# A change to a kernel

A Trainium2 kernel in raw Bass. Each change is traced through the code before it is run; then its result is given, and at the end why.

## The inputs

From the reference program:

~~~python
D_MODEL = 1024
BATCH = 1
SEQ = 2048
DEPTH = 1
PL_DIM = 256
MIX_WIDTH = D_MODEL
DIFF_WIDTH = MIX_WIDTH // 2
RWKV_WIDTH = MIX_WIDTH - DIFF_WIDTH
DIFF_HEAD_DIM = 64
DIFF_HEADS = DIFF_WIDTH // (2 * DIFF_HEAD_DIM)
RWKV_HEAD = 64
RWKV_HEADS = RWKV_WIDTH // RWKV_HEAD
D_DECAY_LORA = 64
D_AAA_LORA = 64
D_GATE_LORA = 160
IN_COLS = 3 * DIFF_WIDTH + 3 * RWKV_WIDTH
ROPE_THETA = 10000.0
Q_BLOCK = 128
NORM_EPS = 1e-6
SUBLN_EPS = 1e-5
GN_EPS = 64e-5
N_GROUPS = 4
EXPERTS_PER_GROUP = 8
N_EXPERTS = N_GROUPS * EXPERTS_PER_GROUP
TOP_K = 2
D_EXPERT = 512
MOE_BLOCK = 128
MAX_POS_OFFSET = 1024
kernel_name = "hymba_diffattn_rwkv7_hmoe_block"
~~~

The reference program's inputs, by name, type and shape:

~~~text
x: float32 [1, 2048, 1024]
p: float32 [1, 1, 2048, 256]
positions: int32 [1, 2048]
attn_norm_g: float32 [1, 1024]
w_in: float32 [1, 1024, 3072]
q_norm_g: float32 [1, 64]
k_norm_g: float32 [1, 64]
lambda_q1: float32 [1, 64]
lambda_k1: float32 [1, 64]
lambda_q2: float32 [1, 64]
lambda_k2: float32 [1, 64]
diff_out_g: float32 [1, 128]
mu_rkv: float32 [1, 3, 512]
mu_wag: float32 [1, 3, 1024]
w0: float32 [1, 512]
w_lora_a: float32 [1, 1024, 64]
w_lora_b: float32 [1, 64, 512]
a0: float32 [1, 512]
a_lora_a: float32 [1, 1024, 64]
a_lora_b: float32 [1, 64, 512]
g_lora_a: float32 [1, 1024, 160]
g_lora_b: float32 [1, 160, 512]
k_k: float32 [1, 512]
k_a: float32 [1, 512]
r_k: float32 [1, 8, 64]
gn_w: float32 [1, 512]
gn_b: float32 [1, 512]
w_out: float32 [1, 1024, 1024]
moe_norm_g: float32 [1, 1024]
w_group: float32 [1, 1024, 4]
w_expert_router: float32 [1, 4, 1024, 8]
w_gate: float32 [1, 32, 1024, 512]
w_up: float32 [1, 32, 1024, 512]
w_down: float32 [1, 32, 512, 1024]
w_pl: float32 [1, 256, 1024]
pl_norm_g: float32 [1, 1024]
pl_gate_norm_g: float32 [1, 1024]
w_pl_gate: float32 [1, 1024, 1024]
~~~

## The kernel

This version passes the check below. Parts that the changes do not touch are left out, as marked.

~~~python
import math
from contextlib import ExitStack, nullcontext
import numpy as np
import concourse.bass as bass
from concourse import mybir
F32 = mybir.dt.float32
I32 = mybir.dt.int32
BF16 = mybir.dt.bfloat16
U32 = mybir.dt.uint32
ALU = mybir.AluOpType
ACT = mybir.ActivationFunctionType
AX = mybir.AxisListType
P = 128
SEQ, D = 2048, 1024
# ... lines 15 to 17 left out
RW = 512
# ... lines 19 to 21 left out
DH = 64
# ... lines 23 to 25 left out
BANK = 512
# ... lines 27 to 33 left out
def phase_project(nc, t, ident):
# ... lines 35 to 47 left out
    Z = {key: n for n, key in enumerate(order)}
    NAMES = (("zr",), ("q", "k"), ("v",), ("zk", "zv"))
    BANKS = 4
    def by_scalar(key):
        return key[0] in ("g", "q") or (key[0] == "v" and key[1] % 2 == 0)
    ACT_EV = {key: n + 1 for n, key in enumerate(k for k in order if by_scalar(k))}
    DVE_EV = {key: n + 1 for n, key in enumerate(k for k in order if not by_scalar(k))}
# ... lines 55 to 59 left out
    with ExitStack() as ctx:
# ... lines 61 to 139 left out
        def _(sp):
# ... lines 141 to 221 left out
            sp.wait_ge(ev_dve, DVE_EV[("a", TILES - 1)])
# ... lines 223 to 271 left out
        def _(act):
            def split(n):
# ... lines 274 to 277 left out
                nc.scalar.copy(w_part(c, 0)[:, k, :].bitcast(F32R), landing(n)).then_inc(w_high, 1)
# ... lines 279 to 281 left out
            def raw(i):
# ... lines 283 to 285 left out
                nc.scalar.copy(hT[s][:, 0:4, 0:1], hT[1 - s][:, 0:4, P:P + 1]).then_inc(hTa, 1)
            def high(i):
# ... lines 288 to 292 left out
                nc.scalar.copy(hs[i % 3][:, 0, :, :].bitcast(F32R), hT[i % 2][:, :, 1:P + 1]).then_inc(h_high, 1)
# ... lines 294 to 301 left out
            def evac(key):
# ... lines 303 to 305 left out
                nc.scalar.copy(stage[n % Z_STAGES][:], pZ[:, Z[key] % BANKS, :]).then_inc(ev_act, 1)
                act.wait_ge(ev_act, ACT_EV[key])
                act.sem_inc(staged[n % Z_STAGES], 1)
            def lora_out(i):
                for name in ("w", "a"):
                    n = STAGED[(name, i)]
                    act.wait_ge(ev_dve, DVE_EV[(name, i)])
                    nc.scalar.activation(stage[n % Z_STAGES][:], stage[n % Z_STAGES][:], ACT.Sigmoid).then_inc(staged[n % Z_STAGES], 1)
                evac(("g", i))
            def l1_high_part(i):
# ... lines 316 to 321 left out
                nc.scalar.copy(mid[3][0:3 * G1, :], pLT[0:3 * G1, 3 * P:4 * P]).then_inc(l1_high, 1)
# ... lines 323 to 358 left out
            nc.scalar.activation(cos_t[:], turns, ACT.Sin, bias=half_pi[:], scale=-1.0).then_inc(s_trig, 1)
            def q_turned(i):
                act.wait_ge(qkT_psum, i + 1)
                act.wait_ge(qT_out, 16 * i)
                nc.scalar.copy(qkT[:, 0:4, :], pT[:, 0, :].rearrange("p (k n) -> p k n", k=4)).then_inc(qkTa, 1)
            for i in range(TILES):
# ... lines 365 to 368 left out
                nc.scalar.copy(qk[s][:, 0:BANK], pZ[:, Z[("q", i)] % BANKS, :]).then_inc(ev_act, 1)
                act.wait_ge(ev_act, ACT_EV[("q", i)])
                act.wait_ge(ev_dve, DVE_EV[("k", i)])
# ... lines 372 to 385 left out
        def _(dve):
            def split(n):
# ... lines 388 to 390 left out
                nc.vector.tensor_tensor(part(1), landing(n), part(0), ALU.subtract).then_inc(w_low, 1)
# ... lines 392 to 401 left out
            def low(i):
                dve.wait_ge(h_high, i + 1)
                part = lambda k: hs[i % 3][:, k, :, :].bitcast(F32R)
                nc.vector.tensor_tensor(part(1), hT[i % 2][:, :, 1:P + 1], part(0), ALU.subtract).then_inc(h_low, 1)
            def evac(key):
# ... lines 407 to 409 left out
                bank = pZ[:, Z[key] % BANKS, :]
                if key[0] in ("w", "a"):
                    nc.vector.tensor_tensor(stage[n % Z_STAGES][:], bank, bias[:, ("w", "a").index(key[0]), :], ALU.add).then_inc(ev_dve, 1)
                else:
                    nc.vector.tensor_copy(stage[n % Z_STAGES][:], bank).then_inc(ev_dve, 1)
                    dve.wait_ge(ev_dve, DVE_EV[key])
                    dve.sem_inc(staged[n % Z_STAGES], 1)
            def evac_mixed(name, i):
                now, past = STAGED[(name, i)], STAGED[(name + "_past", i)]
                bank = pZ[:, Z[(name, i)] % BANKS, :]
# ... lines 420 to 424 left out
                nc.vector.tensor_tensor(stage[now % Z_STAGES][:], bank, stage[past % Z_STAGES][:], ALU.subtract).then_inc(ev_dve, 1)
                dve.wait_ge(ev_dve, DVE_EV[(name, i)])
                dve.sem_inc(staged[past % Z_STAGES], 1)
                dve.sem_inc(staged[now % Z_STAGES], 1)
            def mix_lora():
# ... lines 430 to 435 left out
                nc.vector.tensor_tensor(wl[:, :, 0, :], wl[:, :, 0, :], wl[:, :, 1, :], ALU.subtract).then_inc(s_wl_rdy, 1)
# ... lines 437 to 456 left out
            def l1_low_part(i):
# ... lines 458 to 461 left out
                nc.vector.tensor_tensor(mid[3][G1:2 * G1, :], pLT[G1:2 * G1, 3 * P:4 * P], mid[3][G1:2 * G1, :], ALU.subtract).then_inc(l1T_sb, 1)
            def split_out():
# ... lines 464 to 468 left out
                nc.vector.tensor_tensor(g1_pack[r, :], g1_raw[r, :], g1_pack[r, :], ALU.subtract).then_inc(lw_low, 1)
# ... lines 470 to 505 left out
            def rotate(i):
                s, h = i % 2, DH // 2
                q3 = qn[s].rearrange("p (g d) -> p g d", d=DH)
                dve.wait_ge(ev_act, ACT_EV[("q", i)])
# ... lines 510 to 519 left out
                nc.vector.tensor_reduce(qss[:], qsq[:], AX.X, ALU.add).then_inc(qss_done, 1)
# ... lines 521 to 527 left out
                nc.vector.tensor_tensor(q3, q3, qrs[:].unsqueeze(2).broadcast_to([P, 16, DH]), ALU.mult).then_inc(rot_done, 1)
            for i in range(TILES):
                dve.wait_ge(z_done, Z[("k", i)] + 1)
                nc.vector.tensor_copy(qk[i % 2][:, BANK:D], pZ[:, Z[("k", i)] % BANKS, :]).then_inc(ev_dve, 1)
                dve.wait_ge(ev_dve, DVE_EV[("k", i)])
# ... lines 533 to 547 left out
        def _(pe):
# ... lines 549 to 555 left out
            def free_bank(key):
                n = Z[key] - BANKS
                if n >= 0:
                    if by_scalar(order[n]):
                        pe.wait_ge(ev_act, ACT_EV[order[n]])
                    else:
                        pe.wait_ge(ev_dve, DVE_EV[order[n]])
                return pZ[:, Z[key] % BANKS, :]
            def chunk(p, i, name, c):
                m = p * TILES + i
                bank = free_bank((name, i))
# ... lines 567 to 658 left out
def phase_attention(nc, t, ident, ahead, spent=()):
# ... lines 660 to 681 left out
    with ExitStack() as ctx:
# ... lines 683 to 720 left out
        def _(sp):
# ... lines 722 to 736 left out
            def load_ahead(i, n):
                name, src = (("sig", t["lo"][0]), ("a", t["lo"][1]), ("z", t["zn"]), ("rkv", t["zr"]))[n]
                sp.dma_start(ahead[name][i][:], src[i * P:(i + 1) * P, :]).then_inc(ahead["z_in"][i], 16)
# ... lines 740 to 743 left out
            for g in range(G):
# ... lines 745 to 748 left out
                if g == G // 2 + 8:
                    load_params()
                    for i in range(2):
                        sp.sem_inc(ahead["z_in"][i], Z_IN - 4 * 16)
# ... lines 753 to 757 left out
        def _(pool):
# ... lines 759 to 765 left out
            def first_sums():
                z, rkv = ahead["z"][0], ahead["rkv"][0]
                pool.wait_ge(ahead["z_in"][0], Z_IN)
# ... lines 769 to 773 left out
                pool.tensor_tensor(ahead["kk0"][:], rkv[:, RW:2 * RW], ahead["k_k"][:], ALU.mult)
# ... lines 775 to 789 left out
        def _(act):
            act.wait_ge(lam_s, 1)
            nc.scalar.activation(lexp[:], lsum[:], ACT.Exp).then_inc(lam_e, 1)
# ... lines 793 to 797 left out
            def rescale(g):
                c = CH[g] - 1
                for m in range(2):
                    nc.scalar.activation(fac[g % 2][:, 0:c, m], nmax[g % 2][:, 0:c, m], ACT.Exp,
                                         bias=nmax[g % 2][:, c, m:m + 1], scale=-1.0).then_inc(fac_done, 1)
# ... lines 803 to 808 left out
            def copy_aT(g, u):
# ... lines 810 to 813 left out
                nc.scalar.copy(aT[n % 2][:, 0:U[g][u]], pT[:, 0:U[g][u]]).then_inc(Tc_done, 1)
            def take_o(g):
# ... lines 816 to 818 left out
                nc.scalar.activation(o_n[g % 4][:], pO[:], ACT.Copy, scale=rden[g % 4][:, 0:1]).then_inc(on_done, 1)
# ... lines 820 to 836 left out
        def _(dve):
# ... lines 838 to 846 left out
            nc.vector.tensor_reduce(lsum[:], lprod[:], AX.X, ALU.add).then_inc(lam_s, 1)
# ... lines 848 to 852 left out
            def maxima(n):
# ... lines 854 to 856 left out
                if c == 0:
                    nc.vector.tensor_reduce(now, scores_of(n, W[g][c]), AX.X, ALU.max, negate=True).then_inc(max_done, 1)
# ... lines 859 to 909 left out
        def _(pe):
            pe.wait_ge(half, 1)
            def scores(n):
# ... lines 913 to 930 left out
                else:
                    mid = WIDE - BANK
                    tail = product(0, BANK, w, not diag)
                    if diag:
                        tail = add(0, mask_h)
                    tail.then_inc(tail_done, 1)
# ... lines 937 to 975 left out
HV = 8
CK = 64
DECAY = math.exp(-0.5)
GN_EPS = 64e-5
LEVELS = (1, 2, 4, 8, 16, 32)
class Events:
    def __init__(self, sem, names):
        self.sem, self.at = sem, {n: k + 1 for k, n in enumerate(names)}
        assert len(self.at) == len(names)
        self.n, self.seen = len(names), 0
    def value(self, name, step):
        return self.nth(self.at[name], step)
    def nth(self, k, step):
        return step * self.n + (self.n + k)
    def in_order(self, name):
        assert self.at[name] == self.seen % self.n + 1, (name, self.seen % self.n)
        self.seen += 1
AB = "ab"
PE_JOBS = ["G3a", "G3b", "G1a", "G1b", "G2a", "G2b",
           "Tr0", "X1a", "X1b", "Wa", "TX1a", "TX1b", "Wb",
           "Tr1", "X2a", "X2b", "MR0", "MR1", "TX2a", "TX2b", "NN0", "NN1", "cum",
           "Tr2", "X3a", "X3b", "S0", "TX3a", "TX3b", "Y0", "S1",
           "Tr3", "X4a", "X4b", "Ya", "Yb", "TX4a", "TX4b", "D",
# ... lines 999 to 1010 stand in the diff
QUARTER = P // 4
Z_IN, ZK_IN = 24 * 16, 8 * 16
CHUNKS = (slice(0, CK), slice(CK, 2 * CK))
# ... lines 1014 to 1019 stand in the diff
    for back, names in ((0, PE_JOBS[:k]), (1, PE_JOBS[k:])):
        same = [other for other in names if bank_of(other) == bank_of(name)]
        if same:
            return same[-1], back
def ahead_inputs(nc, ctx, top):
    sem = lambda n: ctx.enter_context(nc.semaphore(n))
    at = [top + k * KD * BANK * 4 for k in range(2)]
    view = lambda n, cols, k, first: nc.alloc_sbuf_tensor_at(f"{n}{k}", [P, cols], F32, offset=at[k] + first * 4)
    return {"at": at, "z": [view("c_z", 3 * RW, k, 0) for k in range(2)], "rkv": [view("c_rkv", 3 * RW, k, 3 * RW) for k in range(2)],
            "sig": [view("c_sig", RW, k, 6 * RW) for k in range(2)], "a": [view("c_a", RW, k, 7 * RW) for k in range(2)],
            "w_out": [nc.alloc_sbuf_tensor_at(f"d_w_out{k}", [P, KD, BANK], F32, offset=at[k]) for k in range(2)],
            "z_in": [sem(f"C_z_in{k}") for k in range(2)], "zk_in": [sem(f"C_zk_in{k}") for k in range(2)], "s_w": [sem(f"D_w_out{h}") for h in range(2)], "mix_in": [sem(f"D_mix_in{s}") for s in range(2)]}
def ahead_masks(nc, mixes, masks, ahead):
    right = lambda n, shape, d=F32: masks.enter_context(nc.sbuf_tensor(n, shape, d, side="right"))
    ahead["mix"] = [mixes.enter_context(nc.sbuf_tensor(f"d_mix{s}", [P, D], F32, side="right")) for s in range(2)]
    mix_at = nc.sbuf_top
    for n, name in enumerate(("k_k", "k_a", "r_k", "kk0")):
        ahead[name] = nc.alloc_sbuf_tensor_at(f"c_{name}", [P, RW], F32, offset=mix_at + n * RW * 4)
    ahead["cst"] = right("c_consts", [P, 4, HV]); ahead["maskG"] = right("c_maskG", [P, 2, P]); ahead["maskC"] = right("c_maskC", [P, 2, CK])
    ahead["i64"] = right("c_i64", [P, CK]); ahead["ind"] = right("c_ind", [P, 2])
    ahead["lv"] = right("c_levels", [P, len(LEVELS), CK], I32); ahead["bits"] = right("c_bits", [P, 3, CK], I32)
def make_masks(pool, ahead, made):
# ... lines 1042 to 1050 left out
    for c in range(2):
        r = slice(c * CK, c * CK + CK)
# ... lines 1053 to 1079 left out
def phase_rwkv(nc, t, ident, ahead, spent=()):
    with ExitStack() as ctx:
        sb = lambda n, s, d=F32: ctx.enter_context(nc.sbuf_tensor(n, s, d))
        sem = lambda n: t["semctx"].enter_context(nc.semaphore(n))
        two = lambda n, s, d=F32: [sb(f"{n}{k}", s, d) for k in range(2)]
        z, rkv, sig, a = (ahead[n] for n in ("z", "rkv", "sig", "a")); g = two("c_g", [P, RW])
        k_k, k_a, r_k, kk0, cst, maskG, maskC, i64, ind, lv = (ahead[n] for n in ("k_k", "k_a", "r_k", "kk0", "cst", "maskG", "maskC", "i64", "ind", "lv"))
        gn_w = sb("c_gnw", [P, RW]); gn_b = sb("c_gnb", [P, RW])
        Pt = sb("c_P", [P, RW]); iP = sb("c_invP", [P, RW]); cumsb = sb("c_cum", [P, RW]); Pex = sb("c_Pex", [P, RW])
        sq = sb("c_sq", [P, RW]); sqk = sb("c_sqk", [P, RW]); kp = sb("c_kp", [P, RW]); kkn = sb("c_kkn", [P, RW]); bb = sb("c_b", [P, RW])
        rk = sb("c_rkp", [P, RW]); bon = sb("c_bon", [P, HV]); ssk = sb("c_ssk", [P, HV]); rsk = sb("c_rsk", [P, HV])
        AD = two("c_AD", [P, 2, HV, DH])
        BA = two("c_BA", [P, 3 * HV, DH]); Kh = two("c_Kh", [P, RW]); Rh = sb("c_Rh", [P, RW]); V = two("c_V", [P, RW]); bv = two("c_bv", [P, RW])
        cT = two("c_cT", [P, 4, 4, P])
        pc = two("c_pc", [P, 2, 4])
        Bh = [b[:, 0:HV, :].rearrange("p h d -> p (h d)") for b in BA]; AR1 = [b[:, HV:3 * HV, :].rearrange("p (h k) n -> p h k n", k=2) for b in BA]; AR2 = two("c_AR2", [P, HV, 2, CK])
        T = two("c_T", [P, HV, CK])
        TT = two("c_TT", [P, HV, CK]); TP = sb("c_TP", [P, 4, 2, CK]); X = sb("c_X", [P, 2, 4, CK]); IX = sb("c_one_plus_X", [P, 2, 4, CK])
        WU = sb("c_WU", [P, HV, 2, DH]); RpT = sb("c_RpT", [P, 4, P]); Y0 = sb("c_Y0", [P, RW])
        MT = sb("c_MT", [P, 2, 4, DH]); NN = sb("c_NN", [P, 2, 4, DH]); St = sb("c_Stmp", [P, 4, DH])
        S = [two(f"c_S{k}", [P, 4, DH]) for k in range(2)]
        y = sb("c_y", [P, RW]); s1 = sb("c_s1", [P, HV]); s2 = sb("c_s2", [P, HV]); rsy = sb("c_rsy", [P, HV]); yo = sb("c_yo", [P, RW])
        ps = ctx.enter_context(nc.psum_tensor("p_ring", [P, 8, BANK], F32))
        z_in = ahead["z_in"]; zk_in = ahead["zk_in"]; g_in = [sem(f"C_g_in{k}") for k in range(2)]; par = sem("C_params"); pc_in = [sem(f"C_pc_in{k}") for k in range(2)]; ends_out = sem("C_ends_out"); o_out = sem("C_out")
        cs_p = sem("C_zero_state"); passed = t["passed"] = sem("passed")
        PE = Events(sem("C_pe"), PE_JOBS); AC = Events(sem("C_act"), ACT_EV)
        DV = Events(sem("C_dve"), DVE_EV); PO = Events(sem("C_pool"), POOL_EV)
        block = ctx.enter_context(nc.Block())
# ... lines 1108 to 1114 stand in the diff
            body(0, 0, {"main", "prep"}, None)
            with eng.Fori(0, (TILES - 2) // 2) as j:
                body(j * 2 + 1, 1, {"main", "tail", "prep"}, j)
                body(j * 2 + 2, 0, {"main", "tail", "prep"}, j)
            body(TILES - 1, 1, {"main", "tail"}, None)
            body(TILES, 0, {"tail"}, None)
        def nth(tile, j, ahead):
            return tile // 2 if isinstance(tile, int) else j + ahead
        def group(name):
            return "tail" if name in TAIL else "prep" if name in PREP else "main"
        def heads(ap):
            return ap.rearrange("p (h d) -> p h d", d=DH)
        @block.sync
        def _(sp):
            for dst, name in ((gn_w, "gn_w"), (gn_b, "gn_b")):
                sp.dma_start(dst[:], t[name].partition_broadcast(P)).then_inc(par, 16)
            def after(e, name, i):
                sp.wait_ge(e.sem, e.value(name, i))
            def load_w_out(h, k, kd):
                p, rows = slice(k * QUARTER, (k + 1) * QUARTER), kd * P + k * QUARTER
                sp.dma_start(ahead["w_out"][h][p, kd, :], t["w_out"][rows:rows + QUARTER, h * BANK:(h + 1) * BANK]).then_inc(ahead["s_w"][h], 16)
            def load_third(i, k, c, dst, name):
                if i >= TILES:
                    return load_w_out(i - TILES, k, c + (0 if name == "zn" else 3))
                p, cols = slice(k * QUARTER, (k + 1) * QUARTER), slice(c * RW, (c + 1) * RW)
                sp.dma_start(dst[i % 2][p, cols], t[name][i * P + k * QUARTER:i * P + (k + 1) * QUARTER, cols]).then_inc((zk_in if c == 1 else z_in)[i % 2], 16)
            def load_lora(i, k, c, dst):
                if i >= TILES:
                    return load_w_out(i - TILES, k, 6 + c)
                p = slice(k * QUARTER, (k + 1) * QUARTER)
                sp.dma_start(dst[i % 2][p, :], t["lo"][c, i * P + k * QUARTER:i * P + (k + 1) * QUARTER, :]).then_inc(z_in[i % 2], 16)
            def load_g(i, k):
                p = slice(k * P // 2, (k + 1) * P // 2)
                sp.dma_start(g[i % 2][p, :], t["lo"][2, i * P + k * P // 2:i * P + (k + 1) * P // 2, :]).then_inc(g_in[i % 2], 16)
            def store(i, k):
                p = slice(k * P // 2, (k + 1) * P // 2)
                sp.dma_start(t["mix"][(i - 1) * P + k * P // 2:(i - 1) * P + (k + 1) * P // 2, RW:2 * RW], yo[p, :]).then_inc(o_out, 16)
            def store_ends(i):
                after(AC, "P", i - 1)
                sp.dma_start(t["ends"][i], Pt[CK - 1:P:CK, :]).then_inc(ends_out, 16)
            def load_ends(i):
                sp.wait_ge(ends_out, 16 * (i + 1))
                with nc.allow_non_contiguous_dma(reason="4 KB of chunk decays, turned onto the partitions"):
                    sp.dma_start(pc[i % 2][:].rearrange("p c a -> p (c a)"), t["ends"][i].rearrange("c (a p) -> p (c a)", p=P)).then_inc(pc_in[i % 2], 16)
            sp.sem_inc(o_out, 32)
            for i in range(2):
                for k in range(2):
                    load_g(i, k)
            store_ends(0)
# ... lines 1164 to 1170 stand in the diff
                after(DV, "kp", i - 1)
                for k, job in enumerate(("X1a", "X1b", "Wa", "TX1a")):
                    after(PE, job, i)
                    load_third(i + 2, k, 1, z, "zn")
                for k, job in enumerate(("TX1b", "Wb", "Tr1", "X2a")):
                    after(PE, job, i)
                    load_third(i + 2, k, 1, rkv, "zr")
                after(PO, "Kh", i - 1)
                for k, job in enumerate(("X2b", "MR1", "TX2b", "NN1")):
                    after(PE, job, i)
                    load_lora(i + 2, k, 1, a)
                for k, job in enumerate(("Tr2", "X3a", "X3b", "S0")):
                    after(PE, job, i)
# ... lines 1184 to 1186 left out
                for k, job in enumerate(("TX3a", "TX3b", "Y0", "S1")):
                    after(PE, job, i)
                    load_third(i + 2, k, 0, rkv, "zr")
                if i >= 2:
                    after(PO, "out", i - 1)
                    for k, job in enumerate(("Tr3", "X4a")):
                        after(PE, job, i)
                        store(i - 1, k)
                    for k, job in enumerate(("X4b", "Ya")):
                        after(PE, job, i)
                        load_g(i, k)
                after(DV, "S1", i)
                if i + 1 < TILES:
                    load_ends(i + 1)
# ... lines 1201 to 1208 stand in the diff
                    load_third(i + 2, k, 2, rkv, "zr")
            sp.wait_ge(o_out, 32 * (TILES - 1))
            for s in range(2):
                sp.dma_start(ahead["mix"][s][:], t["mix"][s * P:(s + 1) * P, :]).then_inc(ahead["mix_in"][s], 16)
            for i in (TILES - 1, TILES):
                after(PO, "out", i)
                store(i, 0)
                store(i, 1)
            for s in spent:
                sp.sem_clear(s)
            sp.wait_ge(o_out, 32 * (TILES + 1))
        @block.gpsimd
        def _(pool):
            for k in range(2):
                pool.memset(S[k][0][:], 0.0)
            pool.tensor_copy(IX[:].rearrange("p c h n -> p (c h) n"), i64[:].unsqueeze(1).broadcast_to([P, HV, CK]))
            pool.drain().then_inc(cs_p, 1)
            def step(i, s, what, j):
                n = 1 - s
                def ev(name, make):
                    if ("next" if name == "kk0" else group(name)) in what:
                        PO.in_order(name)
                        make().then_inc(PO.sem, 1)
                    else:
                        PO.in_order(name)
                        pool.drain().then_inc(PO.sem, 1)
                def mul(out, x0, x1, op=ALU.mult):
                    return lambda: pool.tensor_tensor(out, x0, x1, op)
                real = "prep" in what
                added = isinstance(i, int) and i < 0
                r_, k_, v_ = (slice(c * RW, (c + 1) * RW) for c in range(3))
                if real:
# ... lines 1241 to 1246 stand in the diff
                    pool.tensor_tensor(rk[:], rkv[n][:, r_], kp[:], ALU.mult)
                    pool.drain()
                ev("rk", mul(rk[:], rk[:], r_k[:]))
                if real:
# ... lines 1251 to 1258 stand in the diff
                ev("b", mul(bb[:], kkn[:], a[n][:]))
                if real:
                    pool.drain()
                    pool.wait_ge(PE.sem, PE.value("NN1", i))
                ev("Bh", mul(Bh[n][:], bb[:], iP[:]))
                ev("Kh", mul(Kh[n][:], kp[:], iP[:]))
                if "next" in what:
                    if isinstance(i, int) and i < 0:
                        pool.wait_ge(z_in[s], Z_IN)
                    else:
                        pool.wait_ge(zk_in[s], nth(i + 2, j, 2 - s) * ZK_IN)
                    pool.tensor_tensor(rkv[s][:, k_], rkv[s][:, k_], z[s][:, k_], ALU.add)
                    pool.drain()
                ev("kk0", mul(kk0[:], rkv[s][:, k_], k_k[:]))
                if "tail" in what:
                    pool.wait_ge(DV.sem, DV.value("s2", i))
                ev("rsy", mul(rsy[:], s2[:], cst[:, 2, :], ALU.pow))
                if "tail" in what:
                    pool.wait_ge(par, 16 * 2)
                    pool.wait_ge(DV.sem, DV.value("yn", i))
                    pool.wait_ge(g_in[n], nth(i - 1, j, 0) * 32 + 32)
                    pool.wait_ge(o_out, i * 32)
                    pool.tensor_tensor(yo[:], y[:], gn_w[:], ALU.mult)
# ... lines 1282 to 1292 stand in the diff
            with pool.Fori(0, (TILES - 4) // 2) as j:
                step(j * 2 + 1, 1, {"main", "tail", "prep", "next"}, j)
                step(j * 2 + 2, 0, {"main", "tail", "prep", "next"}, j)
            step(TILES - 3, 1, {"main", "tail", "prep", "next"}, None)
            step(TILES - 2, 0, {"main", "tail", "prep"}, None)
            step(TILES - 1, 1, {"main", "tail"}, None)
            step(TILES, 0, {"tail"}, None)
        @block.scalar
        def _(act):
            def step(i, s, what, j):
                n = 1 - s
                def ev(name, make, *waits):
                    if group(name) in what:
                        for e, other in waits:
                            act.wait_ge(e.sem, e.value(other, i))
                        AC.in_order(name)
                        make().then_inc(AC.sem, 1)
                    else:
                        AC.in_order(name)
                        act.drain().then_inc(AC.sem, 1)
                def evac(name, out, src=None, waits=()):
                    b = bank(name)
                    ev(name, lambda: nc.scalar.copy(out, src(b) if src else b), (PE, name), *waits)
# ... lines 1316 to 1323 left out
                def x_(level, f):
                    evac(f"X{level}{f}", X[:, AB.index(f), :, :], narrow)
                def t_(p):
                    evac(f"T{p}", cT[n][:, p, :, :], lambda b: b.rearrange("p (k n) -> p k n", k=4), ((DV, "MR1"),))
                def turned(f):
                    evac(f"TX5{f}", TT[s][:, half(f), :], narrow)
                def narrow_copy(c):
                    evac(f"NN{c}", NN[:, c, :, :], lambda b: b[:, 0:4 * DH].rearrange("p (a d) -> p a d", d=DH))
                if "prep" in what and not (isinstance(i, int) and i < 0):
                    act.wait_ge(PO.sem, PO.value("kk0", i - 1))
                ev("sqk", lambda: nc.scalar.activation(sqk[:], kk0[:], ACT.Square))
                tr(0)
                x_(1, "a")
                x_(1, "b")
                w_("a")
                w_("b")
# ... lines 1340 to 1368 stand in the diff
                t_(0)
                t_(1)
                t_(2)
                t_(3)
                turned("a")
                turned("b")
            steps(act, step)
        @block.vector
        def _(dve):
            dve.wait_ge(cs_p, 1)
            def step(i, s, what, j):
                n = 1 - s
                started = not (isinstance(i, int) and i < 0)
                def ev(name, make, *waits):
                    if group(name) in what:
                        for e, other in waits:
                            dve.wait_ge(e.sem, e.value(other, i))
                        if name[:2] in ("G3", "TX", "X5"):
                            dve.sem_inc(passed, 1)
                        DV.in_order(name)
                        make().then_inc(DV.sem, 1)
                    else:
                        DV.in_order(name)
                        dve.drain().then_inc(DV.sem, 1)
                def fill_T(name, level, f):
                    def make():
                        src = bank(name)[:, 0:4 * CK].rearrange("p (h n) -> p h n", h=4)
                        m = lv[:, level, :].unsqueeze(1).broadcast_to([P, 4, CK])
                        return nc.vector.copy_predicated(T[s][:, half(f), :], m, src)
                    ev(name, make, (PE, name))
                def add_to_one(f):
                    def make():
                        src = bank(f"X5{f}")[:, 0:4 * CK].rearrange("p (h n) -> p h n", h=4)
                        m = lv[:, 5, :].unsqueeze(1).broadcast_to([P, 4, CK])
                        return nc.vector.copy_predicated(IX[:, AB.index(f), :, :], m, src)
                    ev(f"X5{f}", make, (PE, f"X5{f}"))
                def masked(name, dst, f):
                    ev(name, lambda: nc.vector.tensor_tensor(dst[s][:, half(f), :, :].rearrange("p h k n -> p h (k n)"),
                                                             bank(name).rearrange("p (h n) -> p h n", h=4),
                                                             maskC[:].rearrange("p k n -> p (k n)").unsqueeze(1).broadcast_to([P, 4, P]), ALU.mult),
                       (PE, name))
                if "main" in what:
                    dve.wait_ge(AC.sem, AC.value("T_init", i - 1))
                if "tail" in what:
                    dve.wait_ge(pc_in[n], nth(i - 1, j, 0) * 16 + 16)
                    dve.sem_inc(passed, 1)
                def state(c):
                    def make():
                        dve.wait_ge(AC.sem, AC.value(f"NN{c}", i))
                        nc.vector.tensor_tensor(St[:], bank(f"S{c}")[:, 0:4 * DH].rearrange("p (a d) -> p a d", d=DH), NN[:, c, :, :], ALU.add)
                        dve.drain()
                        dst = S[n][1] if c == 0 else S[s][0]
                        return nc.vector.tensor_tensor(dst[:], St[:], pc[n][:, c, :].unsqueeze(2).broadcast_to([P, 4, DH]), ALU.mult)
                    ev(f"S{c}", make, (PE, f"S{c}"))
                for f in AB:
                    fill_T(f"G3{f}", 0, f)
                for f in AB:
# ... lines 1426 to 1435 stand in the diff
                    dve.wait_ge(z_in[n], nth(i + 1, j, 1) * Z_IN + Z_IN)
                    if started:
                        dve.wait_ge(PO.sem, PO.value("kk0", i - 1))
                    dve.sem_inc(passed, 1)
                    nc.vector.scalar_tensor_tensor(kp[:], a[n][:], -1.0, k_a[:], ALU.add, ALU.mult)
                    dve.drain()
                ev("kp", lambda: nc.vector.scalar_tensor_tensor(kp[:], kp[:], 1.0, rkv[n][:, RW:2 * RW], ALU.add, ALU.mult))
                def turned_products(c):
                    def mr():
                        r, b = CHUNKS[c], bank(f"MR{c}").rearrange("p (a k d) -> p a k d", k=2, d=DH)
                        nc.vector.tensor_tensor(MT[:, c, :, :], b[:, :, 0, :], i64[:].unsqueeze(1).broadcast_to([P, 4, DH]), ALU.add)
                        return nc.vector.tensor_tensor(RpT[:, :, r], b[:, :, 1, :], cT[n][:, :, 1, r], ALU.add)
                    ev(f"MR{c}", mr, (PE, f"MR{c}"))
                turned_products(0)
                for f in AB:
                    fill_T(f"TX2{f}", 2, f)
                turned_products(1)
                if "prep" in what:
                    dve.wait_ge(AC.sem, AC.value("sqk", i))
# ... lines 1455 to 1464 stand in the diff
                if "tail" in what:
                    dve.wait_ge(PO.sem, PO.value("out", i - 1))
                for f in AB:
                    ev(f"Y{f}", lambda: nc.vector.tensor_tensor(heads(y[:])[:, half(f), :], bank(f"Y{f}")[:, 0:4 * DH].rearrange("p (h n) -> p h n", h=4),
                                                                heads(Y0[:])[:, half(f), :], ALU.add), (PE, f"Y{f}"), (AC, "Y0"))
                for f in AB:
                    fill_T(f"TX4{f}", 4, f)
                ev("Ah", lambda: nc.vector.scalar_tensor_tensor(AD[n][:, 0, :, :], heads(kkn[:]), -1.0, heads(Pex[:]), ALU.mult, ALU.mult), (AC, "Pex"), (PE, "Wb"))
                for f in AB:
                    add_to_one(f)
                if "tail" in what:
                    dve.wait_ge(AC.sem, AC.value("sqy", i))
# ... lines 1477 to 1482 stand in the diff
                    nc.vector.tensor_scalar(s1[:], s1[:], 1.0 / DH, None, ALU.mult)
                    dve.drain()
                ev("V", lambda: nc.vector.tensor_tensor(heads(V[n][:]), heads(rkv[n][:, 2 * RW:3 * RW]), s1[:].unsqueeze(2).broadcast_to([P, HV, DH]), ALU.subtract),
                   (PE, "Y0"))
                ev("yn", lambda: nc.vector.tensor_tensor(heads(y[:]), heads(y[:]), rsy[:].unsqueeze(2).broadcast_to([P, HV, DH]), ALU.mult), (PO, "rsy"))
            steps(dve, step)
        @block.tensor
        def _(pe):
            def step(i, s, what, j):
                n = 1 - s
                first = isinstance(i, int) and i < 0
                def ready(names, waits):
# ... lines 1495 to 1499 left out
                    for e in (AC, DV, PO):
                        at_ = [(-back, e.at[other]) for who, other, back in asked if who is e]
                        if at_:
                            back, n_ = max(at_)
                            pe.wait_ge(e.sem, e.nth(n_, i + back))
                def skipped(name):
                    if group(name) in what:
                        return False
                    PE.in_order(name)
                    pe.drain().then_inc(PE.sem, 1)
                    return True
                def job(name, make, *waits):
                    if not skipped(name):
                        ready((name,), waits)
                        PE.in_order(name)
                        make(bank(name)).then_inc(PE.sem, 1)
                def two_jobs(names, make, *waits):
# ... lines 1517 to 1520 left out
                    for n_ in range(8):
                        for k, name in enumerate(names):
                            last = make(bank(name), k, n_)
                            if n_ == 7:
                                PE.in_order(name)
                                last.then_inc(PE.sem, 1)
# ... lines 1527 to 1541 left out
                def at(h):
                    return slice(DH * (h % 2), DH * (h % 2) + DH)
                def cum(b):
                    return nc.tensor.matmul(b, maskG[:, 1, :], sig[n][:], start=True, stop=True)
                def g3(b, h):
                    for c in range(2):
                        r = slice(c * CK, c * CK + CK)
# ... lines 1549 to 1613 left out
                if "prep" in what:
                    pe.wait_ge(z_in[n], nth(i + 1, j, 1) * Z_IN + Z_IN)
# ... lines 1616 to 1686 left out
def phase_out(nc, t, ident, logits, emb, ahead):
    with ExitStack() as ctx:
        sb = lambda n, s, d=F32: ctx.enter_context(nc.sbuf_tensor(n, s, d))
        sem = lambda n: t["semctx"].enter_context(nc.semaphore(n))
# ... lines 1691 to 1704 left out
        passed = t["passed"]
        block = ctx.enter_context(nc.Block())
        @block.sync
        def _(sp):
# ... lines 1709 to 1720 left out
            def step(i, s):
# ... lines 1722 to 1725 left out
                sp.dma_start(t["y"][bass.ds(i * 2 * P + BLOCKS // 2 * P, 2 * P), :].rearrange("(b p) n -> p b n", p=P),
                             zeros[:].unsqueeze(1).broadcast_to([P, 2, D])).then_inc(z_out, 16)
# ... lines 1728 to 1744 left out
        def _(pool):
            pool.memset(zeros[:], 0.0).then_inc(zeroed, 1)
            rsqrt = Rsqrt(pool, sb, "d_rsqrt", sem("D_rsqrt"))
            def step(i, s):
                pool.wait_ge(ss_done, i + 1)
                pool.sem_inc(passed, 1)
# ... lines 1751 to 1753 left out
        def _(act):
# ... lines 1755 to 1757 left out
            def copy_hT(i):
                act.wait_ge(hT_psum, i + 1)
                nc.scalar.copy(h2T[:, 0:4, :], p_hT[:, 0, :].rearrange("p (k n) -> p k n", k=4)).then_inc(hT_a, 1)
# ... lines 1761 to 1782 left out
        def _(dve):
# ... lines 1784 to 1790 left out
            def copy_logits(i):
                dve.wait_ge(lg_psum, i + 1)
                nc.vector.tensor_copy(logits[:, bass.ds(i, 1), :], p_l[:, 0:GROUPS + EXPERTS].unsqueeze(1)).then_inc(lg_sb, 1)
# ... lines 1794 to 1799 left out
            def step(i, s):
# ... lines 1801 to 1812 left out
                dve.sem_inc(x1_done, 1)
# ... lines 1814 to 1882 left out
def phase_route(nc, t, logits, wts, dest, ids, tab, ends, order, wgu, wd, gu_in, up_in, dn_in, emb, ident, rows_of):
    with ExitStack() as ctx:
        sb = lambda n, s, d=F32: ctx.enter_context(nc.sbuf_tensor(n, s, d))
        sem = lambda n: t["semctx"].enter_context(nc.semaphore(n))
# ... lines 1887 to 1894 left out
        before = sb("r_before", [P, P]); ones = sb("r_ones", [P, P])
# ... lines 1896 to 1915 left out
        def _(sp):
            for landed in gu_in + up_in + dn_in:
                sp.sem_inc(landed, 16)
# ... lines 1919 to 1924 left out
        def _(pool):
# ... lines 1926 to 1934 left out
            pool.sem_inc(s_c, 1)
            for i in range(EARLY):
# ... lines 1937 to 1941 left out
                pool.tensor_tensor(flat(1), pT_raw[s], flat(0), ALU.subtract).then_inc(emb["low"], 1)
# ... lines 1943 to 1947 left out
        def _(act):
            def turned(i):
# ... lines 1950 to 1956 left out
                nc.scalar.copy(pT_raw[s], p_pT[:, s, :]).then_inc(emb["act"], 1)
            def stored(i):
# ... lines 1959 to 1962 left out
                nc.scalar.copy(pl_st[s].rearrange("p (h n) -> p h n", h=2), p_pl[:, s]).then_inc(emb["act"], 1)
# ... lines 1964 to 1967 left out
            for i in range(EARLY):
# ... lines 1969 to 1971 left out
                if i == 0:
                    act.wait_ge(s_gm, 1)
                    nc.scalar.activation(gex[:], gex[:], ACT.Exp).then_inc(s_ge, 1)
                if i == 1:
                    act.wait_ge(s_d, 1)
                    nc.scalar.activation(diff[:], diff[:], ACT.Exp).then_inc(s_de, 1)
# ... lines 1978 to 2023 left out
        def _(dve):
# ... lines 2025 to 2039 left out
            tt(gex[:], logits[:, :, 0:GROUPS], gmax[:, :, 0:1].broadcast_to(s4), ALU.subtract).then_inc(s_gm, 1)
# ... lines 2041 to 2060 left out
            tt(diff[:].unsqueeze(2), emax[:, :, 1:2], emax[:, :, 0:1], ALU.subtract).then_inc(s_d, 1)
# ... lines 2062 to 2134 left out
            for q in range(4):
# ... lines 2136 to 2139 left out
                dve.sem_inc(s_ohs, 1)
# ... lines 2141 to 2176 left out
def phase_experts(nc, t, ident, ids, tab, ends, order, wgu, wd, gu_in, up_in, dn_in, w_plg, fin, emb, rows_of, y_out):
    with ExitStack() as ctx:
        sb = lambda n, s, d=F32: ctx.enter_context(nc.sbuf_tensor(n, s, d))
        sem = lambda n: t["semctx"].enter_context(nc.semaphore(n))
# ... lines 2181 to 2191 left out
        passed = passed_sp = t["passed"]; gu_ready = sem("E_gate_ready"); up_ready = sem("E_up_ready"); dn_ready = sem("E_down_ready")
# ... lines 2193 to 2196 left out
        def _(sp):
            for turn in range(PRELOADED, EXPERTS):
                s, n = gu_slot(turn), turn // SLOTS
                e = sp.value_load(order[0:1, turn:turn + 1], min_val=0, max_val=EXPERTS - 1)
                if turn >= SLOTS:
# ... lines 2202 to 2206 left out
                    sp.sem_inc(passed_sp, 1)
# ... lines 2208 to 2213 left out
                sp.sem_inc(passed_sp, 1)
# ... lines 2215 to 2220 left out
            sp.sem_inc(passed_sp, 1)
# ... lines 2222 to 2242 left out
        def _(pool):
            def gather(i):
                if known(i) != 0:
                    pool.wait_ge(xT_psum, i)
                    pool.sem_inc(passed, 1)
                pool.tensor_copy(idx[:], ids[:, bass.ds(i, 1)]).then_inc(idx_ready, 1)
                pool.wait_ge(idx_ready, i + 1)
                pool.sem_inc(passed, 1)
                pool.indirect_dma_start(x[:], None, t["h2"], bass.IndirectOffsetOnAxis(ap=idx[:], axis=0)).then_inc(x_in, 16)
            def loaded(i, loads, row, ready):
                for s, landed in enumerate(loads):
                    count = pool.value_load(tab[0:1, row + s, bass.ds(i, 1)], min_val=16, max_val=32 * EXPERTS)
                    pool.wait_ge(landed, count)
                    pool.sem_inc(passed, 1)
                pool.sem_inc(ready, 1)
# ... lines 2258 to 2262 left out
            def tail(i):
                pool.wait_ge(x_in, i * 16 + 32)
                pool.sem_inc(passed, 1)
# ... lines 2266 to 2269 left out
        def _(act):
# ... lines 2271 to 2304 left out
            def copy_y(i):
# ... lines 2306 to 2308 left out
                nc.scalar.copy(y[:].rearrange("p (a n) -> p a n", a=2), p_y[:]).then_inc(y_done, 1)
# ... lines 2310 to 2330 left out
            def tail(i):
# ... lines 2332 to 2341 left out
        def _(dve):
# ... lines 2343 to 2375 left out
            def tail(i):
                down(i)
            dve.sem_inc(gu_low, 1)
            dve.sem_inc(dn_low, 1)
# ... lines 2380 to 2383 left out
        def _(pe):
# ... lines 2385 to 2398 left out
            def gate_up(i):
# ... lines 2400 to 2402 left out
                for g in range(8):
# ... lines 2404 to 2406 left out
                    bank = (p_g, p_u)[g // 4]
# ... lines 2408 to 2429 left out
            def tail(i):
# ... lines 2431 to 2435 left out
    sem = lambda n: t["semctx"].enter_context(nc.semaphore(n))
# ... lines 2437 to 2442 left out
def phase_final(nc, t, ident, wq, wq_at, wts, dest, fin, emb, ends, y_out):
    with ExitStack() as ctx:
        sb = lambda n, s, d=F32: ctx.enter_context(nc.sbuf_tensor(n, s, d))
        sem = lambda n: t["semctx"].enter_context(nc.semaphore(n))
# ... lines 2447 to 2462 left out
        pl_read = sem("F_pl_read"); out_done = sem("F_out_ready"); stored = [sem(f"F_store{s}") for s in range(2)]; idx_ready = sem("F_idx"); passed = t["passed"]
# ... lines 2464 to 2497 left out
        def _(pool):
            rsqrt = Rsqrt(pool, sb, "f_rsqrt", sem("F_rsqrt"))
            rsqrt_pl = Rsqrt(pool, sb, "f_rsqrt_pl", sem("F_rsqrt_pl"))
            def gather(i):
# ... lines 2502 to 2506 left out
                if i == 0:
                    last = pool.value_load(ends[0:1, 3 * EXPERTS:3 * EXPERTS + 1], min_val=BLOCKS // 2 - 1, max_val=BLOCKS - 2)
                    pool.wait_ge(y_out, last * 16 + 16)
                    pool.sem_inc(passed, 1)
                pool.wait_ge(idx_ready, i * 2 + 2)
                pool.sem_inc(passed, 1)
                for k in range(2):
                    pool.indirect_dma_start(y[s][k][:], None, t["y"], bass.IndirectOffsetOnAxis(ap=idx[s][k][:], axis=0)).then_inc(y_in[s], 16)
            def norm(i):
                pool.wait_ge(ss_done, i + 1)
                pool.sem_inc(passed, 1)
                rsqrt(rstd[:, i % 2:i % 2 + 1], ss[:, i % 2:i % 2 + 1], i, rstd_done)
            def norm_pl(i):
                pool.wait_ge(pss_done, i + 1)
                pool.sem_inc(passed, 1)
# ... lines 2522 to 2537 left out
        def _(act):
# ... lines 2539 to 2563 left out
            def copied(i):
# ... lines 2565 to 2568 left out
                for h in range(2):
                    nc.scalar.copy(out[s][:, h * BANK:(h + 1) * BANK], p_pl[:, h, :]).then_inc(emb["act"], 1)
# ... lines 2571 to 2786 left out
~~~

## The check

Each version is built for the chip and then run in the instruction-level simulator with its race detector on. The run must end, and the outputs must be finite and agree with the reference within bounds. A version can fail by a data race, a semaphore race, a deadlock, NaN or inf, wrong values, a read of memory that it has not written, or a refusal by the build. The simulator fills memory that was never written with NaN and refuses most reads of bytes that still belong to an earlier tile. The race detector takes semaphore waits and drains, with what follows from them, as order. Queue order serves between TensorE's matmuls and transposes, except in the row-tile case below; on another engine it does not order a compute instruction's write after an earlier compute instruction's read, whatever the distance. It also counts as data races, when nothing orders them, two engines on one PSUM bank and 32-partition quadrant, reads included; two matmuls from different row tiles of one tiling mode into one bank and quadrant; and two Pool instructions in which different Q7 cores both read or both write the same 16 partitions, the cores being counted from each operand's start partition. A wait on an engine's compute instruction covers its earlier compute instructions. Most reads of SBUF or PSUM bytes last written under another tensor's name are refused, padding included.

## Change 1, to the kernel above

~~~diff
--- before.py
+++ after.py
@@ -999,12 +999,12 @@
            "Tr4", "X5a", "X5b", "T0", "T1", "T2", "T3", "TX5a", "TX5b"]
 PREP_JOBS = ("cum", "T0", "T1", "T2", "T3")
 TAIL = ("Wa", "Wb", "MR0", "MR1", "NN0", "NN1", "Y0", "S0", "S1", "Ya", "Yb", "sqy", "s2", "yn", "ysum", "rsy", "out")
-PREP = PREP_JOBS + ("P", "cumsb", "Pex", "sqk", "V", "kp", "ssk", "kkn", "Ah", "Bh", "bon", "T_init", "vsum", "kk0", "rsk", "ex", "b", "Kh", "Rh", "rk", "bv")
-ACT_EV = ["sqk", "Tr0", "X1a", "X1b", "Wa", "Wb", "Tr1", "X2a", "X2b", "NN0", "NN1", "Tr2", "X3a", "X3b", "P", "cumsb", "T_init", "Y0",
-          "Tr3", "X4a", "X4b", "Pex", "sqy", "D", "Tr4", "T0", "T1", "T2", "T3", "TX5a", "TX5b"]
-DVE_EV = ["G3a", "G3b", "G1a", "G1b", "G2a", "G2b", "vsum", "TX1a", "TX1b", "kp", "MR0", "TX2a", "TX2b", "MR1", "ssk", "S0", "TX3a", "TX3b",
-          "bon", "kkn", "S1", "Ya", "Yb", "TX4a", "TX4b", "Ah", "X5a", "X5b", "s2", "V", "yn"]
-POOL_EV = ["rk", "rsk", "ex", "Rh", "b", "Bh", "Kh", "kk0", "rsy", "bv", "out"]
+PREP = PREP_JOBS + ("P", "Pex", "sqk", "V", "kp", "ssk", "kkn", "Ah", "Bh", "bon", "T_init", "rkv", "kk0", "rsk", "ex", "b", "Kh", "Rh", "rk")
+ACT_EV = ["sqk", "Tr0", "X1a", "X1b", "Wa", "Wb", "Tr1", "X2a", "X2b", "bv", "NN0", "NN1", "Tr2", "X3a", "X3b", "P", "T_init", "Pex", "Y0",
+          "Tr3", "X4a", "X4b", "sqy", "D", "Tr4", "T0", "T1", "T2", "T3", "TX5a", "TX5b"]
+DVE_EV = ["G3a", "G3b", "G1a", "G1b", "G2a", "G2b", "TX1a", "TX1b", "kp", "MR0", "TX2a", "TX2b", "MR1", "ssk", "ex", "S0", "TX3a", "TX3b",
+          "kkn", "S1", "Ya", "Yb", "TX4a", "TX4b", "Ah", "X5a", "X5b", "s2", "bon", "V", "yn"]
+POOL_EV = ["rkv", "rk", "rsk", "Rh", "b", "Bh", "Kh", "kk0", "rsy", "out"]
 MAIN_JOBS = [n for n in PE_JOBS if n not in PREP_JOBS]
 RING_JOBS = [n for n in MAIN_JOBS if n != "Tr4"]
 BANKS = 6
@@ -1014,6 +1014,8 @@
 def bank_of(name):
     if name == "Tr4":
         return bank_of("TX4a")
+    if name in ("T2", "T3"):
+        return bank_of("G3a" if name == "T2" else "T0")
     return RING_JOBS.index(name) % BANKS if name in RING_JOBS else BANKS + PREP_JOBS.index(name) % 2
 def before_in_bank(name):
     k = PE_JOBS.index(name)
@@ -1108,7 +1110,7 @@
         def bank(name):
             return ps[:, bank_of(name), :]
         def owner(name):
-            ev = {"cum": "cumsb"}.get(name, name)
+            ev = {"cum": "P"}.get(name, name)
             return (AC, ev) if ev in AC.at else (DV, ev)
         def steps(eng, body):
             body(-1, 1, {"prep"}, None)
@@ -1164,7 +1166,7 @@
             load_ends(0)
             for i in range(TILES):
                 after(PE, "cum", i - 1)
-                after(PO, "ex", i - 1)
+                after(DV, "ex", i - 1)
                 for k, job in enumerate(("G3b", "G1b", "G2b", "Tr0")):
                     after(PE, job, i)
                     load_lora(i + 2, k, 0, sig)
@@ -1201,8 +1203,7 @@
                 for k, job in enumerate(("Yb", "TX4a", "TX4b", "D")):
                     after(PE, job, i)
                     load_third(i + 2, k, 2, z, "zn")
-                after(PO, "bv", i - 1)
-                after(DV, "bon", i - 1)
+                after(AC, "bv", i)
                 after(DV, "V", i - 1)
                 for k, job in enumerate(("Tr4", "X5a", "X5b", "T0")):
                     after(PE, job, i)
@@ -1241,6 +1242,7 @@
                     pool.wait_ge(z_in[n], nth(i + 1, j, 1) * Z_IN + Z_IN)
                 if real and not added:
                     pool.tensor_tensor(rkv[n][:, r_], rkv[n][:, r_], z[n][:, r_], ALU.add)
+                ev("rkv", pool.drain if added else mul(rkv[n][:, v_], rkv[n][:, v_], z[n][:, v_], ALU.add))
                 if real:
                     pool.drain()
                     pool.wait_ge(DV.sem, DV.value("kp", i))
@@ -1251,8 +1253,7 @@
                     pool.wait_ge(DV.sem, DV.value("ssk", i))
                 ev("rsk", mul(rsk[:], ssk[:], cst[:, 2, :], ALU.pow))
                 if real:
-                    pool.wait_ge(AC.sem, AC.value("cumsb", i))
-                ev("ex", mul(cumsb[:], cumsb[:], sig[n][:], ALU.subtract))
+                    pool.wait_ge(AC.sem, AC.value("P", i))
                 ev("Rh", mul(Rh[:], rkv[n][:, r_], Pt[:]))
                 if real:
                     pool.wait_ge(DV.sem, DV.value("kkn", i))
@@ -1282,11 +1283,9 @@
                     pool.drain()
                     pool.tensor_tensor(yo[:], yo[:], gn_b[:], ALU.add)
                     pool.drain()
+                    pool.wait_ge(AC.sem, AC.value("bv", i - 1))
                     pool.tensor_tensor(yo[:], yo[:], bv[n][:], ALU.add)
                     pool.drain()
-                if real:
-                    pool.wait_ge(DV.sem, DV.value("bon", i))
-                ev("bv", lambda: pool.tensor_tensor(heads(bv[n][:]), heads(rkv[n][:, 2 * RW:3 * RW]), bon[:].unsqueeze(2).broadcast_to([P, HV, DH]), ALU.mult))
                 ev("out", mul(yo[:], yo[:], g[n][:]))
             step(-1, 1, {"prep", "next"}, None)
             step(0, 0, {"main", "prep", "next"}, None)
@@ -1340,29 +1339,37 @@
                 tr(1)
                 x_(2, "a")
                 x_(2, "b")
+                def bonus():
+                    for h in range(HV):
+                        c = slice(h * DH, h * DH + DH)
+                        last = nc.scalar.activation(bv[s][:, c], rkv[s][:, 2 * RW + h * DH:2 * RW + h * DH + DH], ACT.Copy, scale=bon[:, h:h + 1])
+                    return last
+                if "main" in what:
+                    act.wait_ge(DV.sem, DV.value("bon", i - 1))
+                    if "tail" in what:
+                        act.wait_ge(PO.sem, PO.value("out", i - 1))
+                ev("bv", bonus)
                 narrow_copy(0)
                 narrow_copy(1)
                 tr(2)
                 x_(3, "a")
                 x_(3, "b")
                 if "prep" in what:
-                    act.wait_ge(PE.sem, PE.value("cum", i))
+                    act.wait_ge(DV.sem, DV.value("ex", i))
                     act.wait_ge(PO.sem, PO.value("Kh", i - 1)) if not (isinstance(i, int) and i < 0) else None
-                    act.wait_ge(PO.sem, PO.value("Bh", i - 1)) if not (isinstance(i, int) and i < 0) else None
                     if not (isinstance(i, int) and i < 0):
                         act.wait_ge(ends_out, i * 16 + 16)
                         act.sem_inc(passed, 1)
                     nc.scalar.activation(Pt[:], bank("cum"), ACT.Exp, scale=-DECAY)
                 ev("P", lambda: nc.scalar.activation(iP[:], bank("cum"), ACT.Exp, scale=DECAY))
-                ev("cumsb", lambda: nc.scalar.copy(cumsb[:], bank("cum")))
                 if "prep" in what and not (isinstance(i, int) and i < 0):
                     act.wait_ge(PE.sem, PE.value("X5b", i - 1))
                 ev("T_init", lambda: nc.scalar.copy(T[n][:], i64[:].unsqueeze(1).broadcast_to([P, HV, CK])))
+                ev("Pex", lambda: nc.scalar.activation(Pex[:], cumsb[:], ACT.Exp, scale=-DECAY), (DV, "ex"))
                 evac("Y0", Y0[:])
                 tr(3)
                 x_(4, "a")
                 x_(4, "b")
-                ev("Pex", lambda: nc.scalar.activation(Pex[:], cumsb[:], ACT.Exp, scale=-DECAY), (PO, "ex"))
                 ev("sqy", lambda: nc.scalar.activation(sq[:], y[:], ACT.Square), (DV, "Yb"))
                 evac("D", AD[s][:, 1, :, :], heads)
                 tr(4)
@@ -1426,10 +1433,6 @@
                     masked(f"G1{f}", AR1, f)
                 for f in AB:
                     masked(f"G2{f}", AR2, f)
-                if "prep" in what:
-                    dve.wait_ge(z_in[n], nth(i + 1, j, 1) * Z_IN + Z_IN)
-                    dve.sem_inc(passed, 1)
-                ev("vsum", dve.drain if not started else lambda: nc.vector.tensor_tensor(rkv[n][:, 2 * RW:3 * RW], rkv[n][:, 2 * RW:3 * RW], z[n][:, 2 * RW:3 * RW], ALU.add))
                 for f in AB:
                     fill_T(f"TX1{f}", 1, f)
                 if "prep" in what:
@@ -1455,10 +1458,10 @@
                     nc.vector.tensor_reduce(ssk[:], heads(sqk[:]), AX.X, ALU.add)
                     dve.drain()
                 ev("ssk", lambda: nc.vector.tensor_scalar(ssk[:], ssk[:], 1e-24, None, ALU.max))
+                ev("ex", lambda: nc.vector.tensor_tensor(cumsb[:], bank("cum"), sig[n][:], ALU.subtract), (PE, "cum"))
                 state(0)
                 for f in AB:
                     fill_T(f"TX3{f}", 3, f)
-                ev("bon", lambda: nc.vector.tensor_reduce(bon[:], heads(rk[:]), AX.X, ALU.add), (PO, "rk"))
                 ev("kkn", lambda: nc.vector.tensor_tensor(heads(kkn[:]), heads(kk0[:]), rsk[:].unsqueeze(2).broadcast_to([P, HV, DH]), ALU.mult),
                    (PO, "rsk"))
                 state(1)
@@ -1477,6 +1480,7 @@
                     nc.vector.tensor_reduce(s2[:], heads(sq[:]), AX.X, ALU.add)
                     dve.drain()
                 ev("s2", lambda: nc.vector.tensor_scalar(s2[:], s2[:], 1.0 / DH, GN_EPS, ALU.mult, ALU.add))
+                ev("bon", lambda: nc.vector.tensor_reduce(bon[:], heads(rk[:]), AX.X, ALU.add), (PO, "rk"), *(((AC, "bv"),) if started else ()))
                 if "prep" in what:
                     nc.vector.tensor_reduce(s1[:], heads(rkv[n][:, 2 * RW:3 * RW]), AX.X, ALU.add)
                     dve.drain()
~~~

### Trace

1. Hunks in order.
 - Event tables: `vsum`, `cumsb` and Pool `ex`/`bv` go. Pool `rkv`, DVE `ex` and ACT `bv` arrive, `bon` moves after `s2`, and `Pex` moves after `T_init`. `bv` leaves PREP.
 - `bank_of`: T2 takes G3a's bank, T3 takes T0's.
 - `owner("cum")` becomes `P`.
 - SP: the sig load waits on DVE `ex`; the rkv v load waits on ACT `bv` of step i.
 - Pool: adds the v columns, drops `ex` and `bv`, waits on `P`, and waits on `bv` i-1 before using `bv[n]`.
 - ACT: `bonus` is eight scaled copies; `P` waits on DVE `ex`; the cumsb copy goes.
 - DVE: `vsum` is removed, `ex` is added from PSUM, and `bon` is moved.

2. Event order, which `in_order` asserts.
 - ACT code: X2b, bv, NN0, NN1, Tr2, X3a, X3b, P, T_init, Pex, Y0, Tr3, X4a, X4b, sqy, D, Tr4. This equals ACT_EV.
 - DVE code: G2b, TX1a, TX1b, kp, MR0, TX2, MR1, ssk, ex, S0, TX3, kkn, S1, Y, TX4, Ah, X5, s2, bon, V, yn. This equals DVE_EV.
 - Pool code: rkv, rk, rsk, Rh, b, Bh, Kh, kk0, rsy, out. Equal again.
 - `bv` is in neither TAIL nor PREP, so it is "main" and runs on steps 0 to 15. Skipped events still increment through a drain.

3. PSUM banks. Counting RING_JOBS gives G3a index 0, Tr3 30, TX4b 36, D 37, X5a 38 and TX5b 41. Bank 0 therefore holds G3a, Tr0, Wb, TX2a, X3b, Tr3, TX4b and now T2. Bank 6 holds cum and T1; bank 7 holds T0 and T3.
 - T2's predecessor from `before_in_bank` is TX4b, same step, owned by DVE.
 - G3a's predecessor is found with k = 0 and back 1. The last bank-0 name is T2, so it waits on ACT T2 of the previous step.
 - T3 follows T0, and T0 follows the previous step's T3. T1 follows cum in the same step, through ACT `P`. cum follows the previous step's T1.
 - How `ready` uses this function is in left-out lines 1495 to 1499; the printed part turns the asked pairs of each engine into one wait, for the latest of them. At step -1, a back-1 value would be k minus the event count, at most 0: there is no earlier step to wait for.
 - Each bank's hand-over is thus named by its real last reader.

4. Can DVE `ex` and ACT meet on bank 6? `ex` waits `(PE, "cum")`. ACT then runs `act.wait_ge(DV.sem, DV.value("ex", i))` before both Exp reads. T1 waits for `P`, whose increment sits on the second Exp, so it covers `ex` and both reads. The next cum waits for ACT T1. No pair is unordered. Operands: `ex` has one PSUM input (bank cum) and one SBUF input (sig), with SBUF output; VectorE allows one PSUM tensor input.

5. Inputs of `ex`. The removed `vsum` block held a z_in wait. Does anything still cover `sig[n]` on DVE? The `kp` block, earlier in the same step, does `dve.wait_ge(z_in[n], ...)`. Reuse of sig: SP waits DVE `ex` i-1 and PE `cum` i-1 before reloading. Reuse of cumsb: ACT's previous `Pex` must have read it, and DVE's `Ah` of step i-1 waited `(AC, "Pex")`. Pex itself is overwritten only after DVE `ex` i, which follows `Ah` i-1, the reader.

6. Pt and iP. The Bh wait is dropped, leaving Kh i-1. Pool order is Rh, Bh, Kh, and a wait on a compute instruction covers the engine's earlier compute instructions, so the readers of Pt and iP are covered. The ends DMA still has its `ends_out` wait. Pool reads Pt and iP after `AC P`, which covers both writes.

7. The v sum on Pool. Step -1 uses `pool.drain`, as the old DVE line also did for tile 0. Step 0 handles tile 1: Pool waits z_in[1], adds r, adds v, drains. Readers:
 - DVE's `s1` reduction and `V` follow `kkn`, which waited `(PO, "rsk")` in the same step; rsk is after rkv.
 - ACT `bonus` at step i reads `rkv[s]` after DVE `bon` i-1, which waited `(PO, "rk")`.
 
 Reload of z's v columns at SP iteration i: SP has already passed `after(PO, "Kh", i - 1)`, which covers the Pool read. Reload of rkv's v columns waits ACT `bv` i and DVE `V` i-1. Both remaining readers are there. At i = 14, `load_w_out(0, ...)` writes the same column blocks (kd 2, 5, 6) behind the same waits.

8. Does losing `after(PO, "ex", i - 1)` expose the semaphore z_in? Tile i+2 increments z_in[s] while Pool might still wait for tile i. DVE `ex` alone does not show that Pool has passed its wait, so this is a real question. The first load also waits PE `G3b` i. G3a waits on ACT T2 i-1, and T's `cT[n]` is turned from Pool's scaled products; the waits of T are in left-out lines. They were needed for correct G3 before and are not in the diff. For zk_in, `kp` i-1 waited `(kk0, i-2)`, and SP waits `kp`.

9. `bv` and `bon`. bv[s] is written at step i. Its last reader is Pool's tail in step i-1, where that slot is n; ACT waits `PO out` i-1 whenever tail is on. Step 0: no tail, no reader. Step 1: slot 1, first use; Pool then reads slot 0 after `AC bv` 0. Step 16: Pool reads slot 1 after `AC bv` 15. The event is on the eighth copy, covering all eight. Slices run 1024 + 64h up to 1536, inside 3·512.
 bon is rewritten after `(AC, "bv")` of the same step; at step -1 there is no such wait and no reader.
 rk: the later `bon` still reads it. Pool's next write to rk waits `DV kp` of the next step, which is after `bon` on DVE.
 A `[P,1]` scale for a Copy activation is a form the Trainium skill's ScalarE page gives ("ScalarE: Activation LUTs": scale may be a per-partition pointer).

10. Cycles.
 - ACT `P` i needs DVE up to `ex` i: TX2 and MR1 need PE and earlier ACT events, ssk needs `sqk`, and cum needs the previous T1, the inputs and the PE jobs before it. Nothing there needs `P` i.
 - DVE `kkn` needs `rsk`, which Pool issues before its wait on `P`.
 - ACT `bv` i needs `PO out` i-1. That needs `yn` i-1, g loads, and o_out at 32·(i-1), reached by the store after PE `X4a` i-1. All belong to step i-1 or earlier. SP reaches that store after `AC bv` i-2 at most.
 - DVE `bon` i needs `bv` i, which needs `bon` i-1: the index falls each time.
 
 At step -1, main events on ACT drain, then `P` waits on real `ex`. No loop closes.

11. Values. cum minus sig feeds `Pex` as before; the bonus is v times bon per head, with v already summed. The V subtraction writes to another buffer, so rkv's v stays whole until reload.

12. Weighing. No fault was followed to its end. The riskiest new access is `bonus`, reading `rkv[s]` and `bon` a step later than before. It is closed by `after(AC, "bv", i)` for the reload, by `((AC, "bv"),)` on `bon`, and by the `PO out` wait for bv. Second is T2 in bank 0, resting on `before_in_bank` and the partly unseen `ready`. A pass is the forecast.

Verdict before the run: it passes the check (chance of passing: 87 in 100).

### Result

The version passed the check. It also gave the right result on a Trainium2 chip.

## Why change 1 passed

A near version failed with a data race:

~~~text
PsumBankConflict: PSUM bank conflict (core 0): DVE READ(p_ring) and the earlier Activation READ(p_ring) both use PSUM bank 6, partitions 0-31, and nothing orders them: the earlier instruction is Activation instruction #934 and engine DVE is only synchronized with Activation instructions through #932.
Prior Instruction I-14275 : ACT Activation out=[dt.float32@c_invP_set:[[512, 128], [1, 512]]] in=[dt.float32@p_ring_set+3072:[[4096, 128], [1, 512]], 0, 0.6065306597126334, 0] func=ActivationFunctionType.Exp  update:S[C_act]++1
[cut]
~~~

From that version to this one:

~~~diff
--- before.py
+++ after.py
@@ -1111,5 +1111,5 @@
             return ps[:, bank_of(name), :]
         def owner(name):
-            ev = {"cum": "ex"}.get(name, name)
+            ev = {"cum": "P"}.get(name, name)
             return (AC, ev) if ev in AC.at else (DV, ev)
         def steps(eng, body):
@@ -1356,5 +1356,5 @@
                 x_(3, "b")
                 if "prep" in what:
-                    act.wait_ge(PE.sem, PE.value("cum", i))
+                    act.wait_ge(DV.sem, DV.value("ex", i))
                     act.wait_ge(PO.sem, PO.value("Kh", i - 1)) if not (isinstance(i, int) and i < 0) else None
                     if not (isinstance(i, int) and i < 0):
~~~

The easiest place to break is bank 6. `bank("cum")` now has two readers on different engines: DVE `ex` (`bank("cum")` minus `sig[n]`) and ACT's two `ACT.Exp` reads into `Pt` and `iP`.

The line that keeps it right is `act.wait_ge(DV.sem, DV.value("ex", i))` before the first Exp. It puts DVE's read before both ACT reads. `{"cum": "P"}` goes with it: the bank's owner becomes the last reader, and the increment of `P` sits on the second Exp, so a wait on it covers everything before. The next `ex` comes after the next `cum`, which follows ACT's T1 in that bank.

The near version had `act.wait_ge(PE.sem, PE.value("cum", i))` and owner `ex`. ACT and DVE then both started from PE's `cum`. The message shows that: instruction I-14275 writes `c_invP` with scale 0.6065, reading p_ring at element 3072 = 6 · 512, so bank 6. The other side is a DVE read that the printed part of the message does not name; bank 6 holds only `cum` and `T1`, and ACT reads `T1`, so it is `ex`.

The deciding rule is in the check and the message: two engines on one bank and quadrant conflict, reads included. The Trainium skill's PSUM page agrees and measured such read pairs raising an error on trn2; the near version on a chip: not run.

The trace in hindsight. The forecast was right. Step 4 decided it: it found the wait on `ex` before both Exp reads and `P` as the bank's owner, which is exactly what the near version lacked.

Steps 3 and 4 rest partly on `ready`, part of whose body is left out. Step 8 closed on left-out waits of T and on earlier correctness. Apart from `ready`, printed lines support a firmer chain: T2's predecessor in bank 0 is TX4b; DVE reaches TX4b only after `kkn`, which waited `(PO, "rsk")`, after Pool's `z_in` wait; G3a then follows ACT T2, and SP waits on `G3b`.

The passing run settles the doubts about `z_in`, T2's bank, the `bv`/`bon` hand-over and cycles for this version in the simulator; the chip run shows the right values.

To carry over. When a copy out of PSUM is removed and a second engine starts reading the bank directly, check that one of the two readers waits for the other, although both only read, and that the bank's release names the later one.
